# A change to a kernel

A Trainium2 kernel in Tile. Each change is traced through the code before it is run; then its result is given, and at the end why.

## The inputs

From the reference program:

~~~python
D_MODEL = 1024
BATCH = 1
SEQ = 512
DEPTH = 1
DEC_BATCH = 8
DEC_SEQ = 8
PAST_LEN = 4096
PAGE_SIZE = 128
N_HEADS_A = 8
HEAD_DK = 128
HEAD_DV = 128
D_QK = N_HEADS_A * HEAD_DK
D_VA = N_HEADS_A * HEAD_DV
D_CONV = 2 * D_QK + D_VA
CONV_W = 4
DELTA_CHUNK = 64
MLP_CHUNK = 128
N_GROUPS_B = 8
D_B = 1024
GROUP_DIM_B = D_B // N_GROUPS_B
D_FF = ((8 * D_MODEL // 3 + 255) // 256) * 256
SPLIT_POINTS = (D_CONV,
                D_CONV + D_VA,
                D_CONV + D_VA + N_HEADS_A,
                D_CONV + D_VA + 2 * N_HEADS_A,
                D_CONV + D_VA + 2 * N_HEADS_A + 2 * D_B)
D_IN = D_CONV + D_VA + 2 * N_HEADS_A + 2 * D_B + 2 * D_MODEL
kernel_name = "hybrid_gdn_chunkmlp_decoder_step"
_drawn_inputs = setup_inputs
def setup_inputs(seed: int = 0) -> dict:
    key = jax.random.key(seed)
    ks = jax.random.split(key, 24)
    f32 = jnp.float32
    def nrm(k, shape, scale):
        return jax.random.normal(k, shape, f32) * scale
    def gain(k, shape):
        return 1.0 + 0.05 * jax.random.normal(k, shape, f32)
    dt = jax.random.uniform(ks[8], (DEPTH, N_HEADS_A), f32, 0.001, 0.1)
    return {
        "x_prompt": nrm(ks[0], (BATCH, SEQ, D_MODEL), 1.0),
        "x_sample": nrm(ks[1], (DEC_BATCH, DEC_SEQ, D_MODEL), 1.0),
        "state_delta": nrm(ks[2], (DEPTH, DEC_BATCH, N_HEADS_A, HEAD_DK, HEAD_DV), 0.1),
        "state_conv": nrm(ks[3], (DEPTH, DEC_BATCH, CONV_W - 1, D_CONV), 1.0),
        "norm_pre_mix": gain(ks[4], (DEPTH, D_MODEL)),
        "w_in": nrm(ks[5], (DEPTH, D_MODEL, D_IN), D_MODEL ** -0.5),
        "conv_w": nrm(ks[6], (DEPTH, CONV_W, D_CONV), CONV_W ** -0.5),
        "a_log": jnp.log(jax.random.uniform(ks[7], (DEPTH, N_HEADS_A), f32, 1.0, 16.0)),
        "dt_bias": jnp.log(jnp.expm1(dt)),
        "delta_norm_w": gain(ks[9], (DEPTH, HEAD_DV)),
        "sgu_ln_w": gain(ks[10], (DEPTH, D_B)),
        "sgu_ln_b": nrm(ks[11], (DEPTH, D_B), 0.02),
        "w_spatial": nrm(ks[12], (DEPTH, N_GROUPS_B, MLP_CHUNK, MLP_CHUNK), MLP_CHUNK ** -0.5),
        "b_spatial": 1.0 + 0.1 * jax.random.normal(ks[13], (DEPTH, N_GROUPS_B, MLP_CHUNK), f32),
        "w_proj_a": nrm(ks[14], (DEPTH, D_VA, D_MODEL), D_VA ** -0.5),
        "w_proj_b": nrm(ks[15], (DEPTH, D_B, D_MODEL), D_B ** -0.5),
        "w_out": nrm(ks[16], (DEPTH, D_MODEL, D_MODEL), D_MODEL ** -0.5),
        "norm_post_mix": gain(ks[17], (DEPTH, D_MODEL)),
        "norm_pre_ffn": gain(ks[18], (DEPTH, D_MODEL)),
        "w_ffn_in": nrm(ks[19], (DEPTH, D_MODEL, 2 * D_FF), D_MODEL ** -0.5),
        "w_ffn_out": nrm(ks[20], (DEPTH, D_FF, D_MODEL), D_FF ** -0.5),
        "norm_post_ffn": gain(ks[21], (DEPTH, D_MODEL)),
    }
def setup_inputs(seed=0):
    import zlib
    import numpy as np
    out = dict(_drawn_inputs(seed))
    spreads = {}
    factors = {'sgu_ln_b': 2.835}
    for name, (base, spread) in spreads.items():
        noise = np.random.default_rng([zlib.crc32(name.encode()), seed]).standard_normal(out[name].shape)
        drawn = base * np.exp(spread * noise) if base else spread * noise
        out[name] = __import__('jax').numpy.asarray(drawn.astype(out[name].dtype))
    for name, factor in factors.items():
        out[name] = (out[name] * factor).astype(out[name].dtype)
    return out
~~~

## The kernel

This version passes the check below. Parts that the changes do not touch are left out, as marked.

~~~python
from contextlib import ExitStack
import concourse.bass as bass
import concourse.tile as tile
from concourse import mybir
F32 = mybir.dt.float32
F32R = mybir.dt.float32r
BF16 = mybir.dt.bfloat16
AF = mybir.ActivationFunctionType
ALU = mybir.AluOpType
P = 128
D = 1024
KT = 8
NS = 64
NP = 512
T = NS + NP
SPL = NS + 2 * P
HF = (slice(0, SPL), slice(SPL, T))
H = 8
DFF = 2816
FT = DFF // P
NB = 32
EPS = 1e-6
C_Q, C_K, C_V, C_Z, C_AB, C_U, C_VM, C_GA, C_GB = 0, 1024, 2048, 3072, 4096, 4112, 5136, 6160, 7184
CONSTS = ["ident", "ones", "triu", "mneg", "triu_s", "ones_s", "mneg_s", "tril_s", "seqm", "seqm4"]
def _host_consts():
    import numpy as np
    i = np.arange(P)
    s = np.arange(NS)
    same = (s[:, None] // 8) == (s[None, :] // 8)
    up = i[:, None] <= i[None, :]
    ups = same & (s[:, None] <= s[None, :])
    parts = {
        "ident": np.eye(P),
        "ones": np.ones((P, P)),
        "triu": up,
# ... lines 36 to 39 left out
        "tril_s": ups.T,
        "seqm4": (s[:, None] // 8) % 4 == np.arange(4)[None, :],
        "seqm": (s[:, None] // 8) == np.arange(8)[None, :],
    }
    off, cols = {}, 0
# ... lines 45 to 48 left out
    for n in CONSTS:
        o, (r, c) = off[n]
        out[:r, o:o + c] = parts[n]
    return out, off
HOST_CONSTS, CONST_OFF = _host_consts()
def tcol(t):
    return (0, NS) if t == 0 else (NS + P * (t - 1), P)
def build(tc, I, O):
    with ExitStack() as ctx:
        _build(ctx, tc, I, O)
def _build(ctx, tc, I, O):
    nc = tc.nc
    V, S, G, TE = nc.vector, nc.scalar, nc.gpsimd, nc.tensor
    ld = nc.sync.dma_start
    st = nc.gpsimd.dma_start
    x_p, x_s = I["x_prompt"][0], I["x_sample"].rearrange("s t d -> (s t) d")
    w_in = I["w_in"][0]
    def pool(name, bufs, **kw):
        return tc.tile_pool(name=name, bufs=bufs, **kw)
    cst = ctx.enter_context(pool("cst", 1))
    wp = ctx.enter_context(pool("wp", 2))
    xk = ctx.enter_context(pool("xk", 2))
    evp = ctx.enter_context(pool("evp", 6))
    gcx = ExitStack()
    gcp = gcx.enter_context(pool("gcp", 1))
    mm = ctx.enter_context(pool("mm", 3, space=bass.MemoryType.PSUM))
    pg = ctx.enter_context(pool("pg", 5, space=bass.MemoryType.PSUM))
    dr = ctx.enter_context(pool("dr", 1, space=bass.MemoryType.DRAM))
    def mmt():
        return mm.tile([P, 512], F32, name="mmps", tag="mmps")
    def bank():
        return pg.tile([P, 512], F32, name="bank", tag="bank")
    def ev(w=T):
        return evp.tile([P, 603], F32, name="ev", tag="ev")[:, :w]
    def tt(out, a, b, op):
        V.tensor_tensor(out=out, in0=a, in1=b, op=op)
    def stt(out, a, s, b, op0, op1):
        V.scalar_tensor_tensor(out=out, in0=a, scalar=s, in1=b, op0=op0, op1=op1)
    def ts(out, a, s1, op0, s2=None, op1=None):
        if op1 is None:
            V.tensor_scalar(out=out, in0=a, scalar1=s1, scalar2=None, op0=op0)
        else:
            V.tensor_scalar(out=out, in0=a, scalar1=s1, scalar2=s2, op0=op0, op1=op1)
    def act(out, a, f, scale=1.0, accum=None):
        S.activation(out=out, in_=a, func=f, scale=scale, accum_out=accum)
    def rsqrt(out, a, eps, tmp, root=None):
        ts(a, a, eps, ALU.add)
        act(out, a, AF.Sqrt)
        V.reciprocal(out=out, in_=out)
        tt(tmp, out, out, ALU.mult)
        tt(tmp, tmp, a, ALU.mult)
        ts(tmp, tmp, -0.5, ALU.mult, 1.5, ALU.add)
        tt(out, out, tmp, ALU.mult)
        if root is not None:
            tt(root, out, a, ALU.mult)
    ident = cst.tile([P, P], F32, name="ident")
    con = gcp.tile([P, HOST_CONSTS.shape[1] - P], F32, name="con")
    def c(n):
        o, (r, w) = CONST_OFF[n]
        return con[:r, o - P:o - P + w]
    ph0 = ExitStack()
    p0 = ph0.enter_context(pool("p0", 3))
    xt0 = {}
    npm = p0.tile([P, D], F32, name="npm", bufs=1)
    for t in range(5):
        _, n = tcol(t)
        xt0[t] = p0.tile([P, D], F32, name=f"xt{t}", tag="xt", bufs=5)
        ld(out=xt0[t][:n], in_=x_s if t == 0 else x_p[(t - 1) * P:t * P])
        if t == 0:
            st(out=npm, in_=I["norm_pre_mix"][0].partition_broadcast(P))
            S.dma_start(out=ident, in_=I["consts"][:, 0:P])
    st(out=con, in_=I["consts"][:, P:])
    feat = p0.tile([P, P], F32, name="feat", bufs=1)
    st(out=feat[0:96], in_=I["conv_w"][0].rearrange("t (n f) -> (t n) f", f=P))
    st(out=feat[96:97], in_=I["delta_norm_w"])
    fcol = gcp.tile([P, 97], F32, name="fcol")
    def convc(tap, tile_i):
        return fcol[:, tap * 24 + tile_i:tap * 24 + tile_i + 1]
    dnw = fcol[:, 96:97]
    dtb = gcp.tile([P, 2, H], F32, name="dtb")
    st(out=dtb[:, 0], in_=I["dt_bias"][0].partition_broadcast(P))
    st(out=dtb[:, 1], in_=I["a_log"][0].partition_broadcast(P))
    def norm_tile(src, n, junk, sm):
        src = src if isinstance(src, list) else [src]
        w = D // len(src)
        ss = sm.tile([P, 5], F32, name="ss", tag="ss", bufs=4)
        for q, a in enumerate(src):
            act(junk[:n, q * w:(q + 1) * w], a[:n], AF.Square, scale=1.0 / 32.0, accum=ss[:n, 3 * q:3 * q + 1])
        if len(src) == 2:
            tt(ss[:n, 0:1], ss[:n, 0:1], ss[:n, 3:4], ALU.add)
        rsqrt(ss[:n, 1:2], ss[:n, 0:1], EPS, ss[:n, 2:3])
        return ss[:, 1:2]
    def split_fm(src, t, hi, lo):
        o, n = tcol(t)
        for q in range(2):
            ps = bank()
            pv = ps.rearrange("p (a b) -> p a b", b=P)[:, :, :n]
            for j in range(4):
                k = 4 * q + j
                TE.transpose(pv[:, j], src[:n, k * P:(k + 1) * P], ident[:n, :n])
            ks = slice(4 * q, 4 * q + 4)
            S.copy(out=hi[:, ks, o:o + n], in_=pv)
            tt(lo[:, ks, o:o + n], pv, hi[:, ks, o:o + n], ALU.subtract)
    def big(p, nm, tag):
        return p.tile([P, KT, T], F32R, name=nm, tag=tag)
    def fm_tiles(p, nm, tag):
        return big(p, nm + "h", tag), big(p, nm + "l", tag)
    def cols(a):
        return [a[:, k] for k in range(KT)]
    XH_, XL_ = fm_tiles(xk, "x", "xk")
    for t in range(5):
        _, n = tcol(t)
        junk = p0.tile([P, D], F32, name="junk", tag="junk", bufs=1)
        r = norm_tile(xt0[t], n, junk, p0)
        xs = p0.tile([P, D], F32, name="xs", tag="xs", bufs=2)
        stt(xs[:n], xt0[t][:n], r[:n], npm[:n], ALU.mult, ALU.mult)
        split_fm(xs, t, XH_, XL_)
    xh, xl = cols(XH_), cols(XL_)
    ps = bank()
    TE.transpose(ps[:, 0:97], feat[0:97], ident[0:97, 0:97])
    S.copy(out=fcol, in_=ps[:, 0:97])
    ph0.close()
    def wsplit(raw, hi, lo):
        S.copy(out=hi, in_=raw)
        tt(lo, raw, hi, ALU.subtract)
    def wunit(w, col, k0, nk):
        raw = wp.tile([P, KT, P], F32, name="wraw", tag="wraw", bufs=2)
        ld(out=raw[:, :nk], in_=w[k0 * P:(k0 + nk) * P, col:col + P].rearrange("(k p) m -> p k m", p=P))
        hi = wp.tile([P, KT, P], F32R, name="whi", tag="whi")
        lo = wp.tile([P, KT, P], F32R, name="wlo", tag="wlo")
        wsplit(raw[:, :nk], hi[:, :nk], lo[:, :nk])
        return hi, lo
    def fm(w, col, hi, lo, evac, nk=KT):
        def part(ps, hf, wh, wl, k0, n):
            for j in range(n):
                k = k0 + j
                for i, (a, b) in enumerate(((wh, hi), (wh, lo), (wl, hi))):
                    TE.matmul(ps, lhsT=a[:, j, :], rhs=b[k][:, HF[hf]],
                              start=(k == 0 and i == 0), stop=(k == nk - 1 and i == 2))
        full = [mmt(), mmt()]
        pss = [full[0][:, :SPL], full[1][:, :T - SPL]]
        for k0 in range(0, nk, KT):
            n = min(KT, nk - k0)
            wh, wl = wunit(w, col, k0, n)
            for hf in range(2):
                part(pss[hf], hf, wh, wl, k0, n)
                if k0 + n == nk:
                    evac(hf, pss[hf], HF[hf])
    def split(src, hi, lo):
        S.copy(out=hi, in_=src)
        tt(lo, src, hi, ALU.subtract)
    gbd = dr.tile([KT, P, T], F32, name="gbd")
    gad = dr.tile([KT, P, T], F32, name="gad")
    pgd = dr.tile([KT, P, T], F32, name="pgd")
    def gate(col, dst, m):
        sg = ev()
        fm(w_in, col + m * P, xh, xl, lambda hf, ps, sl: act(sg[:, sl], ps, AF.Sigmoid))
        st(out=dst[m], in_=sg)
    NGB = 4
    for m in range(NGB):
        gate(C_GB, gbd, m)
    gm = ExitStack()
    gv = gm.enter_context(pool("gv", 1, side="right"))
    vtm = gv.tile([P, 5, D], F32, name="vtm")
    wst = gv.tile([P, 8, P], F32, name="wst")
    wbt = gv.tile([NS, 8, NS], F32, name="wbt")
    bsp = gv.tile([P, 8, P], F32, name="bsp")
    st(out=bsp.rearrange("p g i -> p (g i)"),
       in_=I["b_spatial"].rearrange("l g i -> l (g i)")[0].partition_broadcast(P))
    ab = gcp.tile([P, 5, 16], F32, name="ab")
    NV = 1040
    CH = ((0, 346), (346, 694), (694, 1040))
    pw = ExitStack()
    wv = pw.enter_context(pool("wv", 1))
    lnw = wv.tile([P, 2, D], F32, name="lnw")
    st(out=lnw[:, 0], in_=I["sgu_ln_w"][0].partition_broadcast(P))
    st(out=lnw[:, 1], in_=I["sgu_ln_b"][0].partition_broadcast(P))
    wvh, wvl = [], []
    for k in range(KT):
        raw = wv.tile([P, NV], F32, name="vraw", tag="vraw", bufs=2)
        ld(out=raw[:, 0:D], in_=w_in[k * P:(k + 1) * P, C_VM:C_VM + D])
        ld(out=raw[:, D:NV], in_=w_in[k * P:(k + 1) * P, C_AB:C_AB + 16])
        hi = wv.tile([P, NV], F32R, name=f"vh{k}")
        lo = wv.tile([P, NV], F32R, name=f"vl{k}")
        wsplit(raw, hi, lo)
        wvh.append(hi)
        wvl.append(lo)
    for t in range(5):
        o, n = tcol(t)
        pa, pc, pb = mmt(), bank(), bank()
        outs = (pa[:, :346], pc[:, :348], pb[:, :346])
        for k in range(KT):
            for i, (a, b) in enumerate(((xh, wvh), (xh, wvl), (xl, wvh))):
                for (c0, c1), ps in zip(CH, outs):
                    TE.matmul(ps, lhsT=a[k][:, o:o + P], rhs=b[k][:, c0:c1],
                              start=(k == 0 and i == 0), stop=(k == KT - 1 and i == 2))
        vt = vtm[:n, t]
        act(vt[:, 0:346], pa[:n, :346], AF.Gelu)
# ... lines 247 to 249 left out
        bs = wv.tile([P, 2, 6], F32, name="bs", tag="bs", bufs=2)
        mv = wv.tile([P, 4], F32, name="mv", tag="mv", bufs=2)
        for q in range(2):
            V.bn_stats(out=bs[:n, q], in_=vt[:, q * 512:(q + 1) * 512])
        V.bn_aggr(out=mv[:n, 0:2], in_=bs[:n])
        rsqrt(mv[:n, 2:3], mv[:n, 1:2], 1e-5, mv[:n, 3:4])
        ts(vt, vt, mv[:n, 0:1], ALU.subtract, mv[:n, 2:3], ALU.mult)
        tt(vt, vt, lnw[:n, 0], ALU.mult)
        tt(vt, vt, lnw[:n, 1], ALU.add)
        if t == 0:
            st(out=O["cv_s"].rearrange("l s t d -> (l s t) d"), in_=vt)
        if t == 4:
            st(out=O["cv_p"][0, 0], in_=vt)
    wsn = wv.tile([P, 8, P], F32, name="wsn")
    st(out=wsn, in_=I["w_spatial"][0].rearrange("g i j -> i g j"))
    wbn = wv.tile([NS, 8, 8], F32, name="wbn")
    for s in range(8):
        st(out=wbn[s * 8:(s + 1) * 8], in_=I["w_spatial"][0, :, 0:8, 0:8].rearrange("g i j -> i g j"))
    wbe = wv.tile([NS, 8, NS], F32, name="wbe")
    for g in range(8):
        tt(wbe[:, g].rearrange("p (s j) -> p s j", j=8), wbn[:, g].unsqueeze(1).broadcast_to([NS, 8, 8]),
           c("tril_s").rearrange("p (s j) -> p s j", j=8), ALU.mult)
    for q in range(2):
        ps = bank()
        for j in range(4):
            TE.transpose(ps[:, j * P:(j + 1) * P], wsn[:, 4 * q + j], ident)
        tt(wst[:, 4 * q:4 * q + 4], ps.rearrange("p (a b) -> p a b", b=P),
           c("triu").unsqueeze(1).broadcast_to([P, 4, P]), ALU.mult)
    ps = bank()
    for g in range(8):
        TE.transpose(ps[:NS, g * NS:(g + 1) * NS], wbe[:, g], ident[:NS, :NS])
    V.tensor_copy(wbt, ps[:NS].rearrange("p (a b) -> p a b", b=NS))
    pw.close()
    okc = ExitStack()
    ok = okc.enter_context(pool("ok", 17))
    def okt(nm, dt=F32):
        return ok.tile([P, T], dt, name=nm, tag="ok")
    gat = gcp.tile([P, 12, 5, H], F32, name="gat")
    X, E1, Z, Z2, GL, BETA, GC, EGN, EKD, SSK, SSQ, SSO = (gat[:, i] for i in range(12))
    gm_s = gcp.tile([NS, 8, H], F32, name="gm_s")
    EGL = gcp.tile([P, 4, H], F32, name="egl")
    EGS = gcp.tile([P, 8, H], F32, name="egs")
    gcd = dr.tile([H, T], F32, name="gcd")
    def gates_a():
        a_, b_ = ab[:, :, 0:H], ab[:, :, H:16]
        def bc5(x):
            return x.unsqueeze(1).broadcast_to([P, 5, H])
        tt(X, a_, bc5(dtb[:, 0]), ALU.add)
        stt(E1, X, -1.0, X, ALU.mult, ALU.max)
        act(E1, E1, AF.Exp, scale=-1.0)
        ts(Z, E1, 2.0, ALU.add)
        V.reciprocal(out=Z, in_=Z)
        tt(Z, Z, E1, ALU.mult)
        tt(Z2, Z, Z, ALU.mult)
        ts(GL, Z2, 1.0 / 17.0, ALU.mult, 1.0 / 15.0, ALU.add)
        for q in (13, 11, 9, 7, 5, 3, 1):
            tt(GL, GL, Z2, ALU.mult)
            ts(GL, GL, 1.0 / q, ALU.add)
        tt(GL, GL, Z, ALU.mult)
        ts(X, X, 0.0, ALU.max)
        stt(GL, GL, 2.0, X, ALU.mult, ALU.add)
        act(dtb[:, 1], dtb[:, 1], AF.Exp)
        stt(GL, GL, -1.0, bc5(dtb[:, 1]), ALU.mult, ALU.mult)
        act(BETA, b_, AF.Exp, scale=-1.0)
        ts(BETA, BETA, 1.0, ALU.add)
        V.reciprocal(out=BETA, in_=BETA)
        G.memset(gat[:, 6:12], 1.0)
        tt(gm_s, GL[:NS, 0].unsqueeze(1).broadcast_to([NS, 8, H]), c("seqm").unsqueeze(2).broadcast_to([NS, 8, H]),
           ALU.mult)
    def gates_b():
        ps = bank()
# ... lines 321 to 338 left out
    def gates_c():
        ps = bank()
        TE.transpose(ps[:40, 0:P], GC.rearrange("p t h -> p (t h)"), ident)
        gcT = ev(P)[:40]
        V.tensor_copy(gcT, ps[:40, 0:P])
        for t in range(5):
            o, n = tcol(t)
            st(out=gcd[:, o:o + n], in_=gcT[t * 8:(t + 1) * 8, :n])
    obh, obl = [], []
    for g in range(8):
        ug = ev()
        fm(w_in, C_U + g * P, xh, xl, lambda hf, ps, sl: act(ug[:, sl], ps, AF.Gelu))
        pm = bank()
        for cc in range(4):
            TE.matmul(pm[:, cc * P:(cc + 1) * P], lhsT=vtm[:, 1 + cc, g * P:(g + 1) * P], rhs=wst[:, g],
                      start=True, stop=True)
        pss = bank()
        TE.matmul(pss[:, :NS], lhsT=vtm[:NS, 0, g * P:(g + 1) * P], rhs=wbt[:, g], start=True, stop=True)
        mx = ev()
        tt(mx[:, NS:].rearrange("p (a b) -> p a b", b=P), pm.rearrange("p (a b) -> p a b", b=P),
           bsp[:, g].unsqueeze(1).broadcast_to([P, 4, P]), ALU.add)
        tt(mx[:, :NS].rearrange("p (a b) -> p a b", b=8), pss[:, :NS].rearrange("p (a b) -> p a b", b=8),
           bsp[:, g, 0:8].unsqueeze(1).broadcast_to([P, 8, 8]), ALU.add)
        tt(mx, mx, ug, ALU.mult)
        hi, lo = okt(f"obh{g}", F32R), okt(f"obl{g}", F32R)
        split(mx, hi, lo)
        obh.append(hi)
        obl.append(lo)
        if g in (1, 3, 5):
            (gates_a, gates_b, gates_c)[g // 2]()
    gm.close()
    for m in range(KT):
        sg = ev()
        if m < NGB:
            ld(out=sg, in_=gbd[m])
        def evac(hf, ps, sl):
            if m < NGB:
                tt(sg[:, sl], ps, sg[:, sl], ALU.mult)
            else:
                S.copy(out=sg[:, sl], in_=ps)
        fm(I["w_proj_b"][0], m * P, obh, obl, evac)
        st(out=pgd[m], in_=sg)
    gd = ExitStack()
    dp = gd.enter_context(pool("dp", 1))
    HG = 4
    def dt_(shape, nm, bufs=1, dt=F32):
        return dp.tile(shape, dt, name=nm, tag=nm, bufs=bufs)
    sct = dt_([P, 24, 27], "sct")
    for q in range(3):
        scn = dt_([24, D], "ae", 1)
        st(out=scn, in_=I["state_conv"][0].rearrange("s r f -> (s r) f")[:, q * D:(q + 1) * D])
        ps = bank()
        for j in range(8):
            TE.transpose(ps[:, j * 24:(j + 1) * 24], scn[:, j * P:(j + 1) * P], ident[:24, :24])
        V.tensor_copy(sct[:, q * 8:(q + 1) * 8, 3:], ps[:, 0:192].rearrange("p (a b) -> p a b", b=24))
    NM = 4 * HG
    XT = dt_([P, NM, P], "XT")
    XS = dt_([NS, HG, NS], "XS")
    XH = dt_([P, NM, NS], "XH")
    ZT = dt_([P, 8 * 136], "ZT")
    PRE = [dt_([P, 611], f"pre{i}") for i in range(2)]
    for z in [XT, XS, XH, ZT] + [p_[:, 0:3] for p_ in PRE]:
        G.memset(z, 0.0)
    oF = [None] * H
    def v4(a):
        return a.rearrange("p (a b) -> p a b", b=P)
    def ck(cc):
        return slice(NS + cc * P, NS + (cc + 1) * P)
    def jk():
        return dt_([P, P], "jk", 2, BF16)
    def qkv(h0, F, part, hh):
        ti = part * 8 + h0 + hh
        pre = PRE[ti % 2]
        sv = pre[:, 515:603].rearrange("p (s e) -> p s e", e=11)
        V.tensor_copy(sv[:, :, 0:3], sct[:, ti, 3:].rearrange("p (s e) -> p s e", e=3))
        def evac(hf, ps, sl):
            if hf == 0:
                S.copy(out=sv[:, :, 3:11], in_=ps[:, :NS].rearrange("p (s e) -> p s e", e=8))
                S.copy(out=pre[:, 3:SPL - NS + 3], in_=ps[:, NS:])
            else:
                S.copy(out=pre[:, SPL - NS + 3:515], in_=ps)
        fm(w_in, ti * P, xh, xl, evac)
        V.tensor_copy(sct[:, ti].rearrange("p (q e) -> p q e", e=3),
                      pre[:, 512:611].rearrange("p (q e) -> p q e", e=11)[:, :, 0:3])
        acc = ev(603)
        act(acc[:, 0:600], pre[:, 0:600], AF.Copy, scale=convc(0, ti))
        for tap in range(1, 4):
            stt(acc[:, 0:600], pre[:, tap:tap + 600], convc(tap, ti), acc[:, 0:600], ALU.mult, ALU.add)
        f = okt(f"f{part}_{h0 + hh}")
        act(f[:, NS:], acc[:, 0:512], AF.Silu)
        act(f[:, :NS].rearrange("p (s e) -> p s e", e=8),
            acc[:, 515:603].rearrange("p (s e) -> p s e", e=11)[:, :, 0:8], AF.Silu)
        F[part, hh] = f
    def conv_state(h0, part):
        ti = part * 8 + h0
        ps = bank()
        for j in range(HG):
            TE.transpose(ps[:27, j * P:(j + 1) * P], sct[:, ti + j], ident)
        csn = ev(512)[:27]
        S.copy(out=csn, in_=ps[:27])
        f0 = ti * P
        st(out=O["sc_p"][0, 0][:, f0:f0 + 512], in_=csn[0:3])
        st(out=O["sc_s"][0].rearrange("s r f -> (s r) f")[:, f0:f0 + 512], in_=csn[3:27])
    class Delta:
        pass
    def delta(h0):
        F = {}
# ... lines 446 to 448 left out
        L = Delta()
        def key_tiles():
            return [lambda hh=hh, p=p: qkv(h0, F, p, hh) for p in (1, 0) for hh in hs]
        def alloc():
            L.Kds = dt_([NS, HG, P], "Kds")
            L.sm = sm = dt_([P, 13, 5, HG], "sm", 1)
            L.smf = sm.rearrange("p a t h -> p a (t h)")
            L.IRK, L.FQ = sm[:, 6], sm[:, 7]
            L.CC, L.SCL, L.TMP, L.TM2 = (sm[:, i] for i in (8, 9, 10, 11))
            L.at = dt_([P, NM, P], "at")
            L.ats = dt_([NS, HG, NS], "rq")
            L.vo = dt_([P, HG, P], "vo")
            L.Vps, L.oS = L.vo[:NS], L.vo[NS:P]
            L.ans = dt_([NS, HG, NS], "ans")
        def decay(hh):
            h = h0 + hh
            gcr = ev()
            st(out=gcr, in_=gcd[h].partition_broadcast(P))
            de = ev()
            stt(de[:NS, :NS], gcr[:NS, :NS], GC[:NS, 0, h:h + 1], c("mneg_s"), ALU.subtract, ALU.min)
            for cc in range(4):
                stt(de[:, ck(cc)], gcr[:, ck(cc)], GC[:, 1 + cc, h:h + 1], c("mneg"), ALU.subtract, ALU.min)
            act(de[:NS, :NS], de[:NS, :NS], AF.Exp)
            act(de[:, NS:], de[:, NS:], AF.Exp)
            return gcr, de
        def state_out(part):
            conv_state(h0, part)
        def prep_k(hh):
# ... lines 477 to 488 left out
        def prep_q(hh):
            h = h0 + hh
            sq = bank()
            TE.matmul(sq[NS:P, 0:P], lhsT=F[0, hh][:, :NS], rhs=ident, start=True, stop=True)
            act(jk()[NS:P], sq[NS:P, 0:P], AF.Square, accum=SSQ[NS:P, 0, h:h + 1])
            tq = bank()
            for cc in range(4):
                TE.transpose(tq[:, cc * P:(cc + 1) * P], F[0, hh][:, ck(cc)], ident)
            for cc in range(4):
                act(jk(), tq[:, cc * P:(cc + 1) * P], AF.Square, accum=SSQ[:, 1 + cc, h:h + 1])
        def norm_qk():
            V.tensor_copy(L.sm[:, 0], sel(SSK))
            V.tensor_copy(L.sm[:, 1], sel(SSQ))
            rsqrt(L.smf[:, 2:4], L.smf[:, 0:2], EPS, L.smf[:, 4:6], L.smf[:, 6:8])
            tt(L.CC, L.sm[:, 2], L.sm[:, 2], ALU.mult)
            tt(L.CC, L.CC, sel(BETA), ALU.mult)
            ts(L.FQ, L.sm[:, 3], P ** -0.5, ALU.mult)
# ... lines 506 to 527 left out
        def invert():
            at, ats = L.at, L.ats
            NE = NM * 4 + 2 * HG
            d1 = dr.tile([NE, NB, NB], F32, name=f"d1_{h0}")
            d2 = dr.tile([2, NE, NB, NB], F32, name=f"d2_{h0}")
# ... lines 533 to 600 left out
        def val_tiles():
            return [lambda hh=hh: val(hh) for hh in hs]
        def val(hh):
            qkv(h0, F, 2, hh)
            ps = bank()
            TE.transpose(ps[:NS, 0:P], F[2, hh][:, :NS], ident)
            ts(L.Vps[:, hh], ps[:NS, 0:P], L.IRK[:NS, 0, hh:hh + 1], ALU.mult)
            tv = bank()
            for cc in range(4):
                TE.transpose(tv[:, cc * P:(cc + 1) * P], F[2, hh][:, ck(cc)], ident)
            Vp[hh] = dt_([P, 4, P], "Vp", HG)
            tt(Vp[hh], v4(tv), L.IRK[:, 1:5, hh:hh + 1].broadcast_to([P, 4, P]), ALU.mult)
            if hh == HG - 1:
                conv_state(h0, 2)
        zv = ZT.rearrange("p (s c) -> p s c", c=136)
        def sample(q):
# ... lines 617 to 639 left out
            for i, hh in enumerate(pr):
                TE.matmul(px[NS:P, i * P:(i + 1) * P], lhsT=L.ans[:, hh], rhs=w2[:, i], start=True, stop=True)
            yield
            tt(oS[:, pr[0]:pr[0] + 2], px[NS:P, 0:256].rearrange("p (a b) -> p a b", b=P), rq[NS:P], ALU.add)
            for i, hh in enumerate(pr):
                h = h0 + hh
                act(jk()[NS:P], oS[:, hh], AF.Square, accum=SSO[NS:P, 0, h:h + 1])
                we = dt_([NS, 4, P], "xe")
                tt(we, w2[:, i].unsqueeze(1).broadcast_to([NS, 4, P]), c("seqm4").unsqueeze(2).broadcast_to([NS, 4, P]),
                   ALU.mult)
                for z in range(2):
                    ps = bank()
                    rows = slice(32 * z, 32 * z + 32)
                    TE.matmul(ps, lhsT=L.Kds[rows, hh], rhs=we[rows].rearrange("p s v -> p (s v)"), start=True, stop=True)
                    for s in range(4):
                        sq = 4 * z + s
                        stt(Si[i][:, sq], Si[i][:, sq], EGS[:, sq, h:h + 1], ps[:, s * P:(s + 1) * P], ALU.mult, ALU.add)
                st(out=O["sd_s"][0, :, h].rearrange("s k v -> k s v"), in_=Si[i])
                yield
        def scan():
            CC = L.CC
            L.oR = oR = dt_([P, HG, 4, P], "at")
            St = {q: dt_([P, 2, P], "St", 2) for q in range(2)}
            for cc in range(4):
                for q in range(2):
# ... lines 665 to 668 left out
                    if cc == 0:
                        for i, hh in enumerate(pr):
                            Rw[i] = Vp[hh][:, 0]
                    else:
                        for i, hh in enumerate(pr):
                            TE.matmul(pA[:, i * P:(i + 1) * P], lhsT=F[1, hh][:, ck(cc)], rhs=S0[:, i],
                                      start=True, stop=True)
                        R = dt_([P, 2, P], "R", 2)
                        for i, hh in enumerate(pr):
                            stt(R[:, i], pA[:, i * P:(i + 1) * P], EGN[:, 1 + cc, h0 + hh:h0 + hh + 1], Vp[hh][:, cc],
                                ALU.mult, ALU.add)
                            Rw[i] = R[:, i]
                    for i, hh in enumerate(pr):
                        TE.matmul(pA[:, 256 + i * P:256 + (i + 1) * P], lhsT=XT[:, hh * 4 + cc], rhs=Rw[i],
                                  start=True, stop=True)
                    w2 = dt_([P, 2, P], "w2", 2)
                    for i, hh in enumerate(pr):
                        act(w2[:, i], pA[:, 256 + i * P:256 + (i + 1) * P], AF.Copy, scale=CC[:, 1 + cc, hh:hh + 1])
                    pB = bank()
                    for i, hh in enumerate(pr):
                        TE.matmul(pB[:, i * P:(i + 1) * P], lhsT=Kd[hh][:, cc], rhs=w2[:, i], start=True, stop=True)
                    pO = pA
                    for i, hh in enumerate(pr):
                        o_ = pO[:, i * P:(i + 1) * P]
                        if cc:
                            TE.matmul(o_, lhsT=F[0, hh][:, ck(cc)], rhs=S0[:, i], start=True, stop=False)
                        TE.matmul(o_, lhsT=an[hh][:, cc * P:(cc + 1) * P], rhs=w2[:, i], start=(cc == 0), stop=True)
                    if cc == 0:
                        V.tensor_copy(S0.rearrange("p a b -> p (a b)"), pB[:, 0:256])
                    else:
                        for i, hh in enumerate(pr):
                            stt(S0[:, i], S0[:, i], EGL[:, cc, h0 + hh:h0 + hh + 1], pB[:, i * P:(i + 1) * P],
                                ALU.mult, ALU.add)
                    for i, hh in enumerate(pr):
                        act(jk(), pO[:, i * P:(i + 1) * P], AF.Square, accum=SSO[:, 1 + cc, h0 + hh:h0 + hh + 1])
                        S.copy(out=oR[:, hh, cc], in_=pO[:, i * P:(i + 1) * P])
                    yield
            for q in range(2):
                st(out=O["sd_p"][0, 0, h0 + 2 * q:h0 + 2 * q + 2].rearrange("h k v -> k h v"), in_=St[q])
        def output():
# ... lines 709 to 711 left out
            ts(TMP, TMP, 1.0 / P, ALU.mult)
            rsqrt(SCL, TMP, EPS, L.TM2)
            tt(SCL, SCL, FQ, ALU.mult)
            yield
            tt(oS, oS, SCL[NS:P, 0].unsqueeze(2).broadcast_to([NS, HG, P]), ALU.mult)
            for hh in hs:
                oF[h0 + hh] = F[0, hh]
            ps = bank()
            for hh in hs:
                TE.transpose(ps[:, hh * NS:(hh + 1) * NS], oS[:, hh], ident[NS:P, NS:P])
            for hh in hs:
                act(oF[h0 + hh][:, :NS], ps[:, hh * NS:(hh + 1) * NS], AF.Copy, scale=dnw)
            yield
            for hh in hs:
                tt(oR[:, hh], oR[:, hh], SCL[:, 1:5, hh:hh + 1].broadcast_to([P, 4, P]), ALU.mult)
                ps = bank()
                for cc in range(4):
                    TE.transpose(ps[:, cc * P:(cc + 1) * P], oR[:, hh, cc], ident)
                act(oF[h0 + hh][:, NS:], ps, AF.Copy, scale=dnw)
                yield
        for n, f in list(locals().items()):
            if callable(f):
                setattr(L, n, f)
        return L
    oah, oal = [None] * H, [None] * H
    def ztile(h):
        sg = ev()
        def evac(hf, ps, sl):
            act(sg[:, sl], ps, AF.Silu)
            tt(sg[:, sl], sg[:, sl], oF[h][:, sl], ALU.mult)
        fm(w_in, C_Z + h * P, xh, xl, evac)
        oah[h], oal[h] = okt(f"oah{h}", F32R), okt(f"oal{h}", F32R)
        split(sg, oah[h], oal[h])
    def gate_b_late(m):
        pbt = ev()
        ld(out=pbt, in_=pgd[m])
        sg = ev()
        def evac(hf, ps, sl):
            act(sg[:, sl], ps, AF.Sigmoid)
            tt(sg[:, sl], sg[:, sl], pbt[:, sl], ALU.mult)
        fm(w_in, C_GB + m * P, xh, xl, evac)
        st(out=pgd[m], in_=sg)
    def weave(gen, tiles, steps):
        n, done = len(tiles), 0
        for i, _ in enumerate(gen):
            while done < n and done * steps < (i + 1) * n:
                tiles[done]()
                done += 1
        for t_ in tiles[done:]:
            t_()
    dA, dB = delta(0), delta(4)
    ga = [lambda m=m: gate(C_GA, gad, m) for m in range(KT)]
    gb = [lambda m=m: gate_b_late(m) for m in range(NGB, KT)]
    zt = [lambda h=h: ztile(h) for h in range(H)]
    def keys(d):
        d.alloc()
        for hh in range(HG):
            d.prep_k(hh)
            d.prep_q(hh)
            yield
        d.norm_qk()
        yield
        d.state_out(1)
        d.state_out(0)
        for hh in range(HG):
            d.gram(hh)
            yield
    def both(d):
        a, b = d.scan(), chain(d.sample(0), d.sample(1))
        for _ in range(10):
            next(a, None)
            yield
            next(b, None)
            yield
    def chain(*gens):
        for g in gens:
            yield from g
    for t_ in dA.key_tiles():
        t_()
# ... lines 791 to 796 left out
    for t_ in zt[4:]:
        t_()
    gd.close()
    mh, ml = map(cols, fm_tiles(xk, "m", "xk"))
    for m in range(KT):
        ga, pb_ = ev(), ev()
        ld(out=ga, in_=gad[m])
        ld(out=pb_, in_=pgd[m])
        def evac(hf, ps, sl):
            tt(ga[:, sl], ps, ga[:, sl], ALU.mult)
            tt(ga[:, sl], ga[:, sl], pb_[:, sl], ALU.add)
            split(ga[:, sl], mh[m][:, sl], ml[m][:, sl])
        fm(I["w_proj_a"][0], m * P, oah, oal, evac)
    okc.close()
    gcx.close()
    hkc = ExitStack()
    hk = hkc.enter_context(pool("hk", 1))
    x1p = ctx.enter_context(pool("x1p", 1, side="right"))
    x1 = x1p.tile([P, 5, D], F32, name="x1")
    wo = ExitStack()
    wop = wo.enter_context(pool("wop", 1, side="right"))
    xrp = wo.enter_context(pool("xrp", 1))
    xrs = [xrp.tile([P, D], F32, name=f"xr{i}") for i in range(2)]
    npx = wop.tile([P, D], F32, name="npx")
    st(out=npx, in_=I["norm_post_mix"][0].partition_broadcast(P))
    woh, wol = [], []
    for k in range(KT):
        raw = wp.tile([P, KT, P], F32, name="wraw", tag="wraw", bufs=2).rearrange("p k m -> p (k m)")
        ld(out=raw, in_=I["w_out"][0, k * P:(k + 1) * P])
        if k < KT - 1:
            hi = wop.tile([P, D], F32R, name=f"oh{k}")
            lo = wop.tile([P, D], F32R, name=f"ol{k}")
        else:
            hi = wp.tile([P, KT, P], F32R, name="whi", tag="whi").rearrange("p k m -> p (k m)")
            lo = wp.tile([P, KT, P], F32R, name="wlo", tag="wlo").rearrange("p k m -> p (k m)")
        wsplit(raw, hi, lo)
        woh.append(hi)
        wol.append(lo)
    npf = wop.tile([P, D], F32, name="npf")
    st(out=npf, in_=I["norm_pre_ffn"][0].partition_broadcast(P))
    HH_, HL_ = big(hk, "hh", "hh"), big(hk, "hl", "hl")
    def wo_mm(t):
        o, n = tcol(t)
        ps = (mmt(), bank())
        for k in range(KT):
            for i, (a, b) in enumerate(((mh, woh), (mh, wol), (ml, woh))):
                for q in range(2):
                    TE.matmul(ps[q], lhsT=a[k][:, o:o + P], rhs=b[k][:, q * 512:(q + 1) * 512],
                              start=(k == 0 and i == 0), stop=(k == KT - 1 and i == 2))
        return ps
    def wo_norm(t, ps):
        o, n = tcol(t)
        xt = xrs[t % 2]
        ld(out=xt[:n], in_=x_s if t == 0 else x_p[(t - 1) * P:t * P])
        r = norm_tile(list(ps), n, x1[:, t], wop)
        for q in range(2):
            qs = slice(q * 512, (q + 1) * 512)
            stt(x1[:n, t, qs], ps[q][:n], r[:n], npx[:n, qs], ALU.mult, ALU.mult)
        tt(x1[:n, t], x1[:n, t], xt[:n], ALU.add)
        r = norm_tile(x1[:, t], n, xt, wop)
        stt(xt[:n], x1[:n, t], r[:n], npf[:n], ALU.mult, ALU.mult)
        split_fm(xt, t, HH_, HL_)
    prev = wo_mm(0)
    for t in range(5):
        cur = wo_mm(t + 1) if t < 4 else None
        wo_norm(t, prev)
        prev = cur
    wo.close()
    hh_, hl_ = cols(HH_), cols(HL_)
    fp = ctx.enter_context(pool("fp", 2, side="right"))
    ah = cols(big(xk, "ah0", "xk")) + cols(big(xk, "ah1", "xk"))
    ah += [fp.tile([P, T], F32R, name=f"ah{k}", bufs=1) for k in range(16, FT)]
    al = [fp.tile([P, T], F32R, name=f"al{k}", bufs=1) for k in range(FT)]
    wfi = I["w_ffn_in"][0]
    for m in range(FT):
        sg = ev()
        fm(wfi, m * P, hh_, hl_, lambda hf, ps, sl: act(sg[:, sl], ps, AF.Silu))
        def evac(hf, ps, sl):
            tt(sg[:, sl], ps, sg[:, sl], ALU.mult)
            split(sg[:, sl], ah[m][:, sl], al[m][:, sl])
        fm(wfi, DFF + m * P, hh_, hl_, evac)
    hkc.close()
    gt = ctx.enter_context(pool("gt", 2))
    ytm = gt.tile([P, 5, D], F32, name="ytm", bufs=1)
    nfx = gt.tile([P, D], F32, name="nfx", bufs=1)
    st(out=nfx, in_=I["norm_post_ffn"][0].partition_broadcast(P))
    ssy = gt.tile([P, 5, 8], F32, name="ssy", bufs=1)
    G.memset(ssy, 1.0)
    for m in range(KT):
        yf = ev()
        fm(I["w_ffn_out"][0], m * P, ah, al, lambda hf, ps, sl: act(yf[:, sl], ps, AF.Copy), nk=FT)
        pt = bank()
        for cc in range(4):
            TE.transpose(pt[:, cc * P:(cc + 1) * P], yf[:, NS + cc * P:NS + (cc + 1) * P], ident)
        for cc in range(4):
            act(ev()[:, :P], pt[:, cc * P:(cc + 1) * P], AF.Square, scale=1.0 / 32.0,
                accum=ssy[:, 1 + cc, m:m + 1])
        ms = slice(m * P, (m + 1) * P)
        tt(ytm[:, 1:5, ms], pt.rearrange("p (a b) -> p a b", b=P), nfx[:, ms].unsqueeze(1).broadcast_to([P, 4, P]),
           ALU.mult)
        pt = bank()
        TE.transpose(pt[:NS, 0:P], yf[:, :NS], ident)
        act(ev()[:NS, :P], pt[:NS, 0:P], AF.Square, scale=1.0 / 32.0, accum=ssy[:NS, 0, m:m + 1])
        tt(ytm[:NS, 0, ms], pt[:NS, 0:P], nfx[:NS, ms], ALU.mult)
    ry = gt.tile([P, 5], F32, name="ry", bufs=1)
    rs_ = gt.tile([P, 2, 5], F32, name="rs_", bufs=1)
    V.tensor_reduce(out=rs_[:, 0], in_=ssy, axis=mybir.AxisListType.X, op=ALU.add)
    rsqrt(ry, rs_[:, 0], EPS, rs_[:, 1])
    for t in range(5):
        _, n = tcol(t)
        stt(x1[:n, t], ytm[:n, t], ry[:n, t:t + 1], x1[:n, t], ALU.mult, ALU.add)
        out = O["y_s"].rearrange("s t d -> (s t) d") if t == 0 else O["y_p"][0, (t - 1) * P:t * P]
        ld(out=out, in_=x1[:n, t])
_INS = ["x_prompt", "x_sample", "state_delta", "state_conv", "norm_pre_mix", "w_in", "conv_w", "a_log", "dt_bias",
        "delta_norm_w", "sgu_ln_w", "sgu_ln_b", "w_spatial", "b_spatial", "w_proj_a", "w_proj_b", "w_out",
        "norm_post_mix", "norm_pre_ffn", "w_ffn_in", "w_ffn_out", "norm_post_ffn"]
_OUTS = {"y_p": (1, 512, 1024), "y_s": (8, 8, 1024), "sd_p": (1, 1, 8, 128, 128), "sc_p": (1, 1, 3, 3072),
         "cv_p": (1, 1, 128, 1024), "sd_s": (1, 8, 8, 128, 128), "sc_s": (1, 8, 3, 3072), "cv_s": (1, 8, 8, 1024)}
def kernel(**inputs):
    import numpy as np
    import concourse.bacc as bacc
    from concourse.bass_utils import run_bass_kernel_spmd
    nc = bacc.Bacc("TRN2", target_bir_lowering=False, num_devices=1)
    arrays, I, O = {}, {}, {}
    for name in _INS:
        arrays[name] = np.ascontiguousarray(inputs[name])
    arrays["consts"] = HOST_CONSTS
    for name, a in arrays.items():
        I[name] = nc.dram_tensor(name, a.shape, mybir.dt.from_np(a.dtype), kind="ExternalInput").ap()
    for name, shape in _OUTS.items():
        O[name] = nc.dram_tensor("out_" + name, shape, F32, kind="ExternalOutput").ap()
    with tile.TileContext(nc) as tc:
        build(tc, I, O)
    r = run_bass_kernel_spmd(nc, [arrays], core_ids=[0])
    return tuple(r.results[0]["out_" + n] for n in _OUTS)
TCKW = {"schedule_with_timeline_sim": True}
~~~

## The check

Each version is built for the chip and then run in the instruction-level simulator with its race detector on. The run must end, and the outputs must be finite and agree with the reference within bounds. A version can fail by a data race, a semaphore race, a deadlock, NaN or inf, wrong values, a read of memory that it has not written, or a refusal by the build. The simulator fills memory that was never written with NaN and refuses most reads of bytes that still belong to an earlier tile. Tile gives a tile its slot at its first write; tiles of one tag take their slots in the order in which the code first writes them, while other ready work may be reordered; a deadlock over slots is found when the kernel is built.

## Change 1, to the kernel above

~~~diff
--- before.py
+++ after.py
@@ -171,29 +171,40 @@
     def wsplit(raw, hi, lo):
         S.copy(out=hi, in_=raw)
         tt(lo, raw, hi, ALU.subtract)
-    def wunit(w, col, k0, nk):
+    def wunit(w, col, k0, nk, wq=None):
         raw = wp.tile([P, KT, P], F32, name="wraw", tag="wraw", bufs=2)
         ld(out=raw[:, :nk], in_=w[k0 * P:(k0 + nk) * P, col:col + P].rearrange("(k p) m -> p k m", p=P))
-        hi = wp.tile([P, KT, P], F32R, name="whi", tag="whi")
-        lo = wp.tile([P, KT, P], F32R, name="wlo", tag="wlo")
+        hi = (wq or wp).tile([P, KT, P], F32R, name="whi", tag="whi")
+        lo = (wq or wp).tile([P, KT, P], F32R, name="wlo", tag="wlo")
         wsplit(raw[:, :nk], hi[:, :nk], lo[:, :nk])
         return hi, lo
+    def part(ps, hf, unit, k0, n, nk, hi, lo):
+        wh, wl = unit
+        for j in range(n):
+            k = k0 + j
+            for i, (a, b) in enumerate(((wh, hi), (wh, lo), (wl, hi))):
+                TE.matmul(ps, lhsT=a[:, j, :], rhs=b[k][:, HF[hf]],
+                          start=(k == 0 and i == 0), stop=(k == nk - 1 and i == 2))
+    def half_ps(hf):
+        return mmt()[:, :HF[hf].stop - HF[hf].start]
     def fm(w, col, hi, lo, evac, nk=KT):
-        def part(ps, hf, wh, wl, k0, n):
-            for j in range(n):
-                k = k0 + j
-                for i, (a, b) in enumerate(((wh, hi), (wh, lo), (wl, hi))):
-                    TE.matmul(ps, lhsT=a[:, j, :], rhs=b[k][:, HF[hf]],
-                              start=(k == 0 and i == 0), stop=(k == nk - 1 and i == 2))
-        full = [mmt(), mmt()]
-        pss = [full[0][:, :SPL], full[1][:, :T - SPL]]
+        pss = [half_ps(0), half_ps(1)]
         for k0 in range(0, nk, KT):
             n = min(KT, nk - k0)
-            wh, wl = wunit(w, col, k0, n)
+            unit = wunit(w, col, k0, n)
             for hf in range(2):
-                part(pss[hf], hf, wh, wl, k0, n)
+                part(pss[hf], hf, unit, k0, n, nk, hi, lo)
                 if k0 + n == nk:
                     evac(hf, pss[hf], HF[hf])
+    def units(w, col, nk, wq=None):
+        for k0 in range(0, nk, KT):
+            n = min(KT, nk - k0)
+            yield wunit(w, col, k0, n, wq), k0, n
+    def fm_half(hf, us, hi, lo, evac, nk=KT):
+        ps = half_ps(hf)
+        for unit, k0, n in us:
+            part(ps, hf, unit, k0, n, nk, hi, lo)
+        evac(hf, ps, HF[hf])
     def split(src, hi, lo):
         S.copy(out=hi, in_=src)
         tt(lo, src, hi, ALU.subtract)
@@ -868,45 +879,80 @@
     ah += [fp.tile([P, T], F32R, name=f"ah{k}", bufs=1) for k in range(16, FT)]
     al = [fp.tile([P, T], F32R, name=f"al{k}", bufs=1) for k in range(FT)]
     wfi = I["w_ffn_in"][0]
-    for m in range(FT):
-        sg = ev()
-        fm(wfi, m * P, hh_, hl_, lambda hf, ps, sl: act(sg[:, sl], ps, AF.Silu))
+    def keep(dst):
+        return lambda hf, ps, sl: S.copy(out=dst[:, sl], in_=ps)
+    def up_evac(m, sg):
         def evac(hf, ps, sl):
             tt(sg[:, sl], ps, sg[:, sl], ALU.mult)
             split(sg[:, sl], ah[m][:, sl], al[m][:, sl])
-        fm(wfi, DFF + m * P, hh_, hl_, evac)
+        return evac
+    wxc = ExitStack()
+    wx = wxc.enter_context(pool("wx", 1))
+    sg0, ug0, sg1 = ev(), ev(), ev()
+    first = [(list(units(wfi, col, KT, q)), keep(d)) for col, q, d in ((0, None, sg0), (DFF, None, ug0), (P, wx, sg1))]
+    for hf in range(2):
+        for us, evac in first:
+            fm_half(hf, us, hh_, hl_, evac)
+    wxc.close()
+    act(sg0, sg0, AF.Silu)
+    tt(sg0, sg0, ug0, ALU.mult)
+    split(sg0, ah[0], al[0])
+    act(sg1, sg1, AF.Silu)
+    fm(wfi, DFF + P, hh_, hl_, up_evac(1, sg1))
+    for m in range(2, FT):
+        sg = ev()
+        fm(wfi, m * P, hh_, hl_, lambda hf, ps, sl: act(sg[:, sl], ps, AF.Silu))
+        fm(wfi, DFF + m * P, hh_, hl_, up_evac(m, sg))
     hkc.close()
     gt = ctx.enter_context(pool("gt", 2))
+    wy = ctx.enter_context(pool("wy", 3))
     ytm = gt.tile([P, 5, D], F32, name="ytm", bufs=1)
     nfx = gt.tile([P, D], F32, name="nfx", bufs=1)
     st(out=nfx, in_=I["norm_post_ffn"][0].partition_broadcast(P))
     ssy = gt.tile([P, 5, 8], F32, name="ssy", bufs=1)
     G.memset(ssy, 1.0)
-    for m in range(KT):
+    HT = ((0, 1, 2), (3, 4))
+    def y_tile(m):
         yf = ev()
-        fm(I["w_ffn_out"][0], m * P, ah, al, lambda hf, ps, sl: act(yf[:, sl], ps, AF.Copy), nk=FT)
-        pt = bank()
-        for cc in range(4):
-            TE.transpose(pt[:, cc * P:(cc + 1) * P], yf[:, NS + cc * P:NS + (cc + 1) * P], ident)
-        for cc in range(4):
-            act(ev()[:, :P], pt[:, cc * P:(cc + 1) * P], AF.Square, scale=1.0 / 32.0,
-                accum=ssy[:, 1 + cc, m:m + 1])
         ms = slice(m * P, (m + 1) * P)
-        tt(ytm[:, 1:5, ms], pt.rearrange("p (a b) -> p a b", b=P), nfx[:, ms].unsqueeze(1).broadcast_to([P, 4, P]),
-           ALU.mult)
-        pt = bank()
-        TE.transpose(pt[:NS, 0:P], yf[:, :NS], ident)
-        act(ev()[:NS, :P], pt[:NS, 0:P], AF.Square, scale=1.0 / 32.0, accum=ssy[:NS, 0, m:m + 1])
-        tt(ytm[:NS, 0, ms], pt[:NS, 0:P], nfx[:NS, ms], ALU.mult)
-    ry = gt.tile([P, 5], F32, name="ry", bufs=1)
-    rs_ = gt.tile([P, 2, 5], F32, name="rs_", bufs=1)
-    V.tensor_reduce(out=rs_[:, 0], in_=ssy, axis=mybir.AxisListType.X, op=ALU.add)
-    rsqrt(ry, rs_[:, 0], EPS, rs_[:, 1])
-    for t in range(5):
-        _, n = tcol(t)
-        stt(x1[:n, t], ytm[:n, t], ry[:n, t:t + 1], x1[:n, t], ALU.mult, ALU.add)
-        out = O["y_s"].rearrange("s t d -> (s t) d") if t == 0 else O["y_p"][0, (t - 1) * P:t * P]
-        ld(out=out, in_=x1[:n, t])
+        def evac(hf, ps, sl):
+            S.copy(out=yf[:, sl], in_=ps)
+            pt = bank()
+            for i, t in enumerate(HT[hf]):
+                o, n = tcol(t)
+                TE.transpose(pt[:n, i * P:(i + 1) * P], yf[:, o:o + n], ident)
+                act(ev()[:n, :P], pt[:n, i * P:(i + 1) * P], AF.Square, scale=1.0 / 32.0, accum=ssy[:n, t, m:m + 1])
+            if hf == 0:
+                tt(ytm[:NS, 0, ms], pt[:NS, 0:P], nfx[:NS, ms], ALU.mult)
+            i = 1 - hf
+            tt(ytm[:, 1 + 2 * hf:3 + 2 * hf, ms], pt[:, i * P:(i + 2) * P].rearrange("p (a b) -> p a b", b=P),
+               nfx[:, ms].unsqueeze(1).broadcast_to([P, 2, P]), ALU.mult)
+        return m * P, evac
+    def finish(hf):
+        t0, n_ = HT[hf][0], len(HT[hf])
+        ry = gt.tile([P, n_], F32, name="ry", bufs=1)
+        rs_ = gt.tile([P, 2, n_], F32, name="rs_", bufs=1)
+        V.tensor_reduce(out=rs_[:, 0], in_=ssy[:, t0:t0 + n_], axis=mybir.AxisListType.X, op=ALU.add)
+        rsqrt(ry, rs_[:, 0], EPS, rs_[:, 1])
+        for i, t in enumerate(HT[hf]):
+            _, n = tcol(t)
+            out = O["y_s"].rearrange("s t d -> (s t) d") if t == 0 else O["y_p"][0, (t - 1) * P:t * P]
+            for q in range(2):
+                qs = slice(q * 512, (q + 1) * 512)
+                stt(x1[:n, t, qs], ytm[:n, t, qs], ry[:n, i:i + 1], x1[:n, t, qs], ALU.mult, ALU.add)
+                ld(out=out[:, qs], in_=x1[:n, t, qs])
+    for m in range(KT - 2):
+        col, evac = y_tile(m)
+        fm(I["w_ffn_out"][0], col, ah, al, evac, nk=FT)
+    wfo = I["w_ffn_out"][0]
+    (c6, e6), (c7, e7) = y_tile(KT - 2), y_tile(KT - 1)
+    fm_half(0, units(wfo, c6, FT), ah, al, e6, FT)
+    last = list(units(wfo, c7, FT, wy))
+    fm_half(0, last, ah, al, e7, FT)
+    finish(0)
+    fm_half(1, last, ah, al, e7, FT)
+    fm_half(1, units(wfo, c6, FT), ah, al, e6, FT)
+    finish(1)
 _INS = ["x_prompt", "x_sample", "state_delta", "state_conv", "norm_pre_mix", "w_in", "conv_w", "a_log", "dt_bias",
         "delta_norm_w", "sgu_ln_w", "sgu_ln_b", "w_spatial", "b_spatial", "w_proj_a", "w_proj_b", "w_out",
         "norm_post_mix", "norm_pre_ffn", "w_ffn_in", "w_ffn_out", "norm_post_ffn"]
~~~

### Trace

1. Hunks, in order.
   - `wunit` gains `wq`, so `whi`/`wlo` may come from another pool; `wraw` stays in `wp`.
   - `part` moves out of `fm`; `half_ps`, `units` and `fm_half` are new, and each half takes one `mmps` bank.
   - FFN-in: m=0 and the gate of m=1 run half by half through a new pool `wx`; `ev` tiles `sg0, ug0, sg1` are live together.
   - FFN-out: a new pool `wy` (bufs 3), per-half evacuation in `y_tile`, and per-half `finish` with `ry`, `rs_`, `ssy`, `ytm`, `x1`. Tiles 6 and 7 are run in split order.

2. `half_ps(hf)` gives widths `HF[0]` = 320 and `HF[1]` = 576-320 = 256. These are the old `SPL` and `T - SPL`; 320 fp32 is 1280 B of a 2048 B bank. In `fm`, `part(pss[hf], hf, unit, k0, n, nk, hi, lo)` carries the same start rule `k == 0 and i == 0` and stop rule `k == nk - 1 and i == 2`. For nk=22 the chunks are (0,8), (8,8), (16,6), and the last k is 16+5=21. Start and stop each occur once per bank.

3. Could `part` or another new name shadow an older one? `qkv(h0, F, part, hh)`, `conv_state` and `state_out` take `part` as a parameter, which is local. The old `part` was local to `fm`. `delta` publishes its locals on L only; no printed call there needs `units` or `keep`. The name check is clean.

4. FFN-in slots. The list comprehension runs three `wunit` calls first: (0, wp), (DFF, wp), (P, wx).
   - `wraw` has two slots. The third raw needs the first raw's `tt(lo, raw, hi, ...)`, which depends on no matmul of this group.
   - `whi`/`wlo` in `wp` have two slots, taken by units 0 and 1; unit 2 takes the single `wx` slot of each tag.
   - The next claim on `wp` is `fm(wfi, DFF + P, ...)`, after the hf=1 matmuls in code. Unit 0 is released by its own hf=1 part, which waits on nothing later.
   - Each `fm_half` takes one of three `mmps` slots and releases it at the copy. No cycle over slots forms.

5. FFN-in values. `keep(d)` binds its destination as an argument, so late binding does no harm. At hf=0 it writes columns 0:320 of `sg0`, `ug0`, `sg1`; at hf=1 it writes 320:576. Then `act(sg0, sg0, AF.Silu)` reads 576 columns, all written. `tt(sg0, sg0, ug0, ALU.mult)` and `split(sg0, ah[0], al[0])` give silu(gate)*up. For m=1, `sg1` goes through Silu and `up_evac(1, sg1)` multiplies by the DFF+P product. m=2..21 follow the old form. All 22 `ah`/`al` are written; `ah0` (k 0..7) is first written before `ah1` (k 8..15), and the two `xk` slots come from `mh`/`ml`, whose last readers are in `wo_mm`.

6. Does `wx` fit? In bytes per partition: ident 512, `wp` 6*4096=24576, `xk` 2*18432=36864, `evp` 6*2412=14472, `x1` 20480, `hk` 36864, `fp` (6+22)*2304=64512. The sum is 198280; `wx` adds 8192, giving 206472. The Trainium skill's SBUF page puts the usable size at about 208 KiB (212992), so about 6.5 KB stays free. `wxc.close()` comes before `hkc.close()`, which keeps stack order.

7. Does `wy` fit? After `hkc.close()` the sum is 198280-36864=161416. `gt` holds ytm 20480, nfx 4096, ssy 160, `ry` max(12,8) and `rs_` max(24,16), or 24800 with those two rounded to 32 B each. `wy` is 3*2*4096=24576. The total is 210792. Rounding each `ev` slot from 2412 to 2432 adds 120: 210912. Against about 212,800, about 1,900 bytes remain. For comparison, the output-projection phase sums to 76424+36864+20480+8192+65536, plus about 128 for `ss`, or 207624. The sum fits, narrowly.

8. Unit lifetimes in FFN-out. `last = list(units(wfo, c7, FT, wy))` makes three `whi` and three `wlo` in `wy`, exactly its 3 slots per tag, while their raws rotate through `wp`. They are read by `fm_half(0, last, ...)` and `fm_half(1, last, ...)`, with no fourth claim. The c6 units are a fresh generator each time, made and consumed chunk by chunk in `wp`. The 6-wide chunk writes `hi[:, :6]`, and `part` reads j<6 only, so no unwritten bytes are read.

9. `y_tile` evacuation, half 0. t=0,1,2 cover yf columns 0:64, 64:192, 192:320, all just written by `S.copy(out=yf[:, sl], in_=ps)`. The transposes write `pt[:64, 0:128]`, `pt[:, 128:256]`, `pt[:, 256:384]`. The reads are `pt[:NS, 0:P]` into ytm tile 0 and, with i=1, `pt[:, 128:384]` into ytm tiles 1:3. Partitions 64..127 of the first block are never read.
   Half 1: t=3,4 cover columns 320:448 and 448:576; i=0 reads `pt[:, 0:256]` into ytm 3:5. Shapes [P,2,P] match on both sides.

10. Does a later transpose destroy an earlier block in that bank? The PSUM page states that `first_mm` clears bits and not data, and nothing accumulates here. ScalarE squares, VectorE multiplies and further transposes share the bank across engines; such a collision is a hardware error, but Tile's dependency tracking serializes same-bank access of one tensor by two engines. No unordered pair is left.

11. `ev` pressure: `yf6` is live from its hf=0 copy to the end, `yf7` from its own hf=0 copy to its hf=1 copy and transposes. Each `ev()[:n, :P]` junk tile frees after its ACTIVATE. Two long-lived tiles out of six slots leave four rotating. Slots come at first write, so the early `ev()` for `yf7` holds nothing.

12. `finish(0)` reads `ssy[:, 0:3]` and ytm tiles 0..2 for every m. By then m=0..5 ran both halves, and c6 and c7 ran hf=0. Partitions 64..127 of `ssy[:, 0]` hold the memset 1.0. The reduce gives [P,3] into `rs_[:, 0]`; `ry[:n, i:i+1]` indexes i=0..2. `finish(1)` follows both hf=1 runs and reads `ssy[:, 3:5]`, [P,2], i=0..1. The second `ry` and `rs_` claim the single slots after the first's readers, none of which waits on `finish(1)`.

13. Output: for each t, two 512-column halves of `x1` are updated in place and stored through `out[:, qs]`. The ten stores cover disjoint regions and both halves of each row block. The operands are fp32 SBUF, legal for VectorE.

14. Left-out lines (`_host_consts`, `gates_b`, `gram`, `invert`, `output`, `prep_k`, `sample`, `scan`) do not decide any changed place. Weighing: no fault was found. The riskiest new access is the `wy` weight set held across `finish(0)`; its 3 slots per tag for exactly three chunks, and the 210912-byte total, close it. The remaining exposure is the 2 KB space margin. The forecast is a pass.

Verdict before the run: it passes the check (chance of passing: 86 in 100).

### Result

The version passed the check.

## Why change 1 passed

A near version deadlocked:

~~~text
DeadlockException: Deadlock detected!
Tile wraw_12035 (needed by I-12036, InstDMACopy from kernel.py::176) is waiting for a slot of tag 'wraw' (without tag= or offset=, a tile's tag is its name) of pool 'wp' (bufs=2); all of that tag's slots are held by wraw_12023, wraw_12029.
Tile whi_12025 (needed by I-12027, InstTensorCopy from kernel.py::172) is waiting for a slot of tag 'whi' (without tag= or offset=, a tile's tag is its name) of pool 'wy' (bufs=3); all of that tag's slots are held by whi_12007, whi_12013, whi_12019.
If the tiles on a line above must be live at the same time, raise bufs= for their tag or give some of them another tag.
[cut]
~~~

From that version to this one (the hunks that bear on the fault; 2 others are left out):

~~~diff
--- before.py
+++ after.py
@@ -197,13 +197,13 @@
                 if k0 + n == nk:
                     evac(hf, pss[hf], HF[hf])
-    def fm_group(w, tiles, hi, lo, nk, wq):
-        units = [[(wunit(w, col, k0, min(KT, nk - k0), wq_), k0, min(KT, nk - k0)) for k0 in range(0, nk, KT)]
-                 for (col, _), wq_ in zip(tiles, wq)]
-        for hf in range(2):
-            for (_, evac), us in zip(tiles, units):
-                ps = half_ps(hf)
-                for unit, k0, n in us:
-                    part(ps, hf, unit, k0, n, nk, hi, lo)
-                evac(hf, ps, HF[hf])
+    def units(w, col, nk, wq=None):
+        for k0 in range(0, nk, KT):
+            n = min(KT, nk - k0)
+            yield wunit(w, col, k0, n, wq), k0, n
+    def fm_half(hf, us, hi, lo, evac, nk=KT):
+        ps = half_ps(hf)
+        for unit, k0, n in us:
+            part(ps, hf, unit, k0, n, nk, hi, lo)
+        evac(hf, ps, HF[hf])
     def split(src, hi, lo):
         S.copy(out=hi, in_=src)
@@ -944,5 +945,13 @@
         col, evac = y_tile(m)
         fm(I["w_ffn_out"][0], col, ah, al, evac, nk=FT)
-    fm_group(I["w_ffn_out"][0], [y_tile(KT - 2), y_tile(KT - 1)], ah, al, FT, (wy, wy))
+    wfo = I["w_ffn_out"][0]
+    (c6, e6), (c7, e7) = y_tile(KT - 2), y_tile(KT - 1)
+    fm_half(0, units(wfo, c6, FT), ah, al, e6, FT)
+    last = list(units(wfo, c7, FT, wy))
+    fm_half(0, last, ah, al, e7, FT)
+    finish(0)
+    fm_half(1, last, ah, al, e7, FT)
+    fm_half(1, units(wfo, c6, FT), ah, al, e6, FT)
+    finish(1)
 _INS = ["x_prompt", "x_sample", "state_delta", "state_conv", "norm_pre_mix", "w_in", "conv_w", "a_log", "dt_bias",
         "delta_norm_w", "sgu_ln_w", "sgu_ln_b", "w_spatial", "b_spatial", "w_proj_a", "w_proj_b", "w_out",
~~~

The place most likely to break was the last pair of FFN-out tiles. For `nk=FT` (22) a tile is cut into chunks of 8, 8 and 6, so holding its weights for both halves takes three `whi` and three `wlo`. Pool `wy` has `bufs=3`.

The near version sent both tiles to it: `(wy, wy)` in `fm_group`, which built all units before any matmul, six per tag. The message shows this: `whi_12025` waits in `wy` while `whi_12007`, `whi_12013` and `whi_12019` hold every slot. These are likely the three chunks of tile `KT - 2`. Their last readers are that tile's hf=1 matmuls, whose `mmps` tile is first written, in code order, after the hf=0 one of tile `KT - 1`, and that one needs `whi_12025`. The wait on `wraw` follows: `wraw_12023` and `wraw_12029` are likely stuck before their split.

This version holds one tile: `last = list(units(wfo, c7, FT, wy))` takes exactly three slots per tag. Tile `c6` is streamed twice through `wp` by `fm_half(0, units(wfo, c6, FT), ...)` and again with hf=1, each chunk freed after its matmuls. The deciding rule, slots given at first write and in code order per tag, comes from the stated check; the slot holders come from the message.

The trace in hindsight. The forecast was right. Step 8 decided it: three units per tag in `wy`, "with no fourth claim", and `c6` remade chunk by chunk in `wp`. Step 4 did the same for the FFN-in group, where two units sit in `wp` and one in `wx`. Step 1 is wrong on one point, which step 4 sets right: only the gate of m=1 takes its `whi`/`wlo` from `wx`, while both units of m=0 take theirs from `wp`. The space totals recount to 206472 (206592 with the `ev` slots rounded as in step 7) and 210912 bytes, leaving about 6,200 and 1,900 of about 212,800. The pass settles the doubt left in step 14 about that margin, as far as the build goes. The bank ordering of step 10 rests on Tile's tracking, and the simulator reported no race; on a chip it is not run. No finding rested on left-out lines; step 14 set those aside.

To carry over. When a change keeps weight chunks alive across two passes, count chunks per tile times tiles held against the `bufs` of their tag, and check that the last reader of each held chunk does not come, in the order of another tag's first writes, after work that needs a further slot.
